# A change to a kernel

A Trainium2 kernel in Tile. Each change is traced through the code before it is run; then its result is given, and at the end why.

## The inputs

From the reference program:

~~~python
D_MODEL = 1024
BATCH = 1
SEQ = 512
DEPTH = 2
CTX_LEN = 256
GRID_W = 64
BLOCK_Q = 128
ROPE_THETA = 10000.0
EPS = 1e-6
GROUP_W = D_MODEL // 4
D_MIX = 4 * GROUP_W
POOL_WINDOWS = (2, 4, 8, 16)
POOL_GC = GROUP_W // len(POOL_WINDOWS)
GQA_HEADS = 4
GQA_KV_HEADS = 2
GQA_HD = GROUP_W // GQA_HEADS
HY_ORDER = 2
HY_C = GROUP_W
HY_BANDS = 8
HY_EMB = 1 + 2 * HY_BANDS
HY_FW = 64
HY_DIRS = 2
HY_DECAY_TARGET = 1e-2
HY_FAST_PCT = 0.3
HY_SLOW_PCT = 1.5
MLA_HEADS = 4
MLA_Q_RANK = D_MODEL // 4
MLA_KV_RANK = D_MODEL // 8
MLA_NOPE = GROUP_W // MLA_HEADS
MLA_ROPE = MLA_NOPE // 2
MLA_V = GROUP_W // MLA_HEADS
N_EXPERTS = 16
EC_CAPACITY = 2
EXPERT_FF = D_MODEL // 2
COL_SIZES = (GQA_KV_HEADS * GQA_HD, GQA_KV_HEADS * GQA_HD, MLA_KV_RANK, MLA_ROPE,
             GQA_HEADS * GQA_HD, MLA_Q_RANK, GROUP_W, (HY_ORDER + 1) * HY_C)
COL_SPLITS = tuple(sum(COL_SIZES[:i + 1]) for i in range(len(COL_SIZES) - 1))
IN_COLS = sum(COL_SIZES)
~~~

The reference program's inputs, by name, type and shape:

~~~text
x: float32 [1, 512, 1024]
c: float32 [1, 1024]
ctx: float32 [1, 256, 1024]
c_ctx: float32 [1024]
norm1_g: float32 [2, 1024]
norm2_g: float32 [2, 1024]
w_mod: float32 [2, 1024, 6144]
b_mod: float32 [2, 6144]
w_in: float32 [2, 1024, 1952]
w_out: float32 [2, 1024, 1024]
pool_w: float32 [2, 4, 64, 64]
pool_scale: float32 [2, 256]
gqa_qnorm_g: float32 [2, 64]
gqa_knorm_g: float32 [2, 64]
hy_conv_w: float32 [2, 3, 768]
hy_conv_b: float32 [2, 768]
hy_f_w1: float32 [2, 17, 64]
hy_f_b1: float32 [2, 64]
hy_f_w2: float32 [2, 64, 64]
hy_f_b2: float32 [2, 64]
hy_f_w3: float32 [2, 64, 1024]
hy_freq: float32 [2, 64]
hy_bias: float32 [2, 2, 256]
mla_cq_g: float32 [2, 256]
mla_w_uq: float32 [2, 256, 384]
mla_ckv_g: float32 [2, 128]
mla_w_ukv: float32 [2, 128, 512]
mla_qnorm_g: float32 [2, 96]
mla_knorm_g: float32 [2, 96]
router_w: float32 [2, 1024, 16]
exp_w_gate: float32 [2, 16, 1024, 512]
exp_w_up: float32 [2, 16, 1024, 512]
exp_w_down: float32 [2, 16, 512, 1024]
~~~

## The kernel

This version passes the check below. Parts that the changes do not touch are left out, as marked.

~~~python
import math
from contextlib import ExitStack
from itertools import chain
import numpy as np
import concourse.bass as bass
import concourse.tile as tile
from concourse import mybir
F32 = mybir.dt.float32
F32R = mybir.dt.float32r
U32 = mybir.dt.uint32
AF = mybir.ActivationFunctionType
OP = mybir.AluOpType
AX = mybir.AxisListType
D = 1024
SEQ = 512
CTX = 256
NT = SEQ + CTX
DEPTH = 2
EPS = 1e-6
N_EXP = 16
GRID_W = 64
GROUPS = [[(128, 256), (0, 128)], [(416, 672)], [(256, 416)], [(672, 928)], [(928, 1184)],
          [(1184, 1440)], [(1440, 1696)], [(1696, 1952)]]
GW = [sum(b - a for a, b in g) for g in GROUPS]
PADW = 816
def blocks_(a):
    k, n = a.shape
    return np.ascontiguousarray(a.reshape(k // 128, 128, n).transpose(1, 0, 2).reshape(128, -1)).astype(np.float32)
# ... lines 29 to 35 left out
    sel16 = (p[:, None] % 32 == np.arange(16)[None, :]).astype(f32)
# ... lines 37 to 39 left out
    def rope(width):
        m = width // 4
        inv = 10000.0 ** (-np.arange(m) / m)
        c, s = np.zeros((SEQ, width)), np.zeros((SEQ, width))
        for h in range(2):
            ang = (pos[h].astype(f32)[:, None] * inv.astype(f32)[None, :]).astype(f32).astype(np.float64)
            o = h * width // 2
            c[:, o:o + m], c[:, o + m:o + 2 * m] = np.cos(ang), np.cos(ang)
            s[:, o:o + m], s[:, o + m:o + 2 * m] = -np.sin(ang), np.sin(ang)
        return [a.reshape(4, 128, width).transpose(1, 0, 2).reshape(128, -1) for a in (c, s)]
# ... lines 50 to 89 left out
SMALL = dict(b_mod=48, norm1_g=8, norm2_g=8, pool_scale=2, conv_w=18, conv_b=6, hy_bias=4, cq_g=2, ckv_g=1)
SMALLW = dict(router=128, pool_w=256, w_uq=768, w_ukv=512)
def offsets(d):
    o, r = 0, {}
    for k, n in d.items():
        r[k] = (o, o + n)
        o += n
    return r, o
SO, SN = offsets(SMALL)
WO, WN = offsets(SMALLW)
# ... lines 100 to 104 left out
    def cols(v):
        return np.asarray(v).reshape(-1, 128).T
# ... lines 107 to 109 left out
    def kblocks(w):
        n = w.shape[-1]
        return np.ascontiguousarray(w.reshape(w.shape[0], 8, 128, n).transpose(0, 2, 1, 3)).reshape(w.shape[0], 128, 8 * n)
# ... lines 113 to 149 left out
    def __init__(self):
        self.active = []
    def add(self, gen):
        self.active.append(gen)
    def tick(self, n=1):
        for _ in range(n):
            for g in list(self.active):
                if next(g, self) is self:
                    self.active.remove(g)
    def drain(self):
        while self.active:
            self.tick()
class Block:
    RING = 3
    FLIGHT = 3
    def __init__(self, ctx, tc, I, out, dbg=None):
        self.ctx, self.tc, self.nc, self.I, self.out = ctx, tc, tc.nc, I, out
        self.dbg = dbg or {}
        nc = self.nc
        enter = ctx.enter_context
        self.const = enter(tc.tile_pool(name="const", bufs=1))
        self.work = enter(tc.tile_pool(name="work", bufs=2))
        self.ring = enter(tc.tile_pool(name="ring", bufs=self.RING))
        self.ps = enter(tc.tile_pool(name="ps", bufs=1, space=bass.MemoryType.PSUM))
        self.dram = enter(tc.tile_pool(name="dram", bufs=1, space=bass.MemoryType.DRAM))
        self.run()
    def pool(self, name, bufs=1, side=None):
        kw = {"side": side} if side else {}
        return self.tc.tile_pool(name=name, bufs=bufs, reuse_waits="tile", **kw)
    def ps1(self):
        return self.ps.tile([128, 512], F32, name="b1", tag="b1", bufs=4)
    def ps2(self):
        return self.ps.tile([128, 1024], F32, name="b2", tag="b2", bufs=2)
    def dump(self, key, ap, where=None):
        if key in self.dbg:
            o = self.dbg[key]
            self.nc.sync.dma_start(o if where is None else o[where], ap)
    def load(self, src, width=2048):
        t = self.ring.tile([128, 2048], F32, name="ringt", tag="ringt")
        self.nc.sync.dma_start(t[:, :width], src)
        return t
    def run(self):
        nc, I = self.nc, self.I
        c = self.const
        self.cst = c.tile([128, I["cst"].shape[1]], F32, name="cst")
# ... lines 195 to 197 left out
        self.sel16 = self.cst[:, 130:146]
# ... lines 199 to 209 left out
        self.ones = c.tile([128, 128], F32, name="ones")
        nc.vector.memset(self.ones, 1.0)
        self.eps = c.tile([128, 1], F32, name="eps")
        nc.vector.memset(self.eps, EPS)
        self.invn = c.tile([128, 9], F32, name="invn")
# ... lines 215 to 219 left out
        self.xs = [d.tile([n, D], F32, name=f"xs{i}") for i, n in enumerate((SEQ, CTX))]
        self.xh = [d.tile([n, D], F32, name=f"xh{i}") for i, n in enumerate((SEQ, CTX))]
        self.spec = {(l, s): d.tile([2, 128, 2 if s == "l" else 1, 2, 2, 256], F32, name=f"spec{l}{s}")
                     for l in range(2) for s in ("l", "c") if (l, s) != (1, "c")}
        self.sqn = {k: c.tile([128, 4], F32, name=f"sqn{k[0]}{k[1]}") for k in self.spec}
        self.mrow = [d.tile([48, 2, 128], F32, name=f"mrow{l}") for l in range(2)]
        cT = c.tile([128, 8, 2], F32, name="cT")
        nc.sync.dma_start(cT, I["cT"].rearrange("p (k s) -> p k s", s=2))
        self.scT = c.tile([128, 8, 32], F32, name="scT")
# ... lines 229 to 244 left out
    def load_small(self, l):
        nc, I, c = self.nc, self.I, self.const
        self.small[l] = c.tile([128, SN], F32, name="small", tag="small", bufs=2)
        nc.gpsimd.dma_start(self.small[l], I["small"][l])
    def sm(self, l, k):
        a, b = SO[k]
        return self.small[l][:, a:b]
    def modulation(self, l):
# ... lines 253 to 255 left out
        mod = self.const.tile([128, 96], F32, name="modT", tag="modT", bufs=2)
        self.modT[l] = mod
        bm = self.sm(l, "b_mod")
        for j in range(12):
# ... lines 260 to 266 left out
            part = self.work.tile([128, 512], F32, name="part", tag="part")
# ... lines 268 to 279 left out
        row = self.work.tile([96, 128], F32, name="mrow", tag="mrow", bufs=1)
# ... lines 281 to 283 left out
    def mod_cols(self, l, seg, s):
        return self.modT[l].rearrange("p (g k s) -> p g k s", g=6, s=2)[:, seg, :, s]
    def scale_shift(self, l, which):
        nc = self.nc
        A = self.const.tile([128, 2, 8], F32, name=f"A{which}", tag=f"A{which}", bufs=2)
        B = self.const.tile([128, 2, 8], F32, name=f"B{which}", tag=f"B{which}", bufs=2)
        g = self.sm(l, f"norm{which}_g")
        base = 3 * (which - 1)
        for s in range(2):
            nc.vector.scalar_tensor_tensor(A[:, s], self.mod_cols(l, base + 1, s), 1.0, g, op0=OP.add, op1=OP.mult)
            nc.vector.tensor_copy(B[:, s], self.mod_cols(l, base, s))
        return A, B
    def filter_loads(self, p):
        nc, I = self.nc, self.I
        self.feats = p.tile([17, NT], F32, name="feats")
        nc.scalar.dma_start(self.feats, I["feats"])
        self.fw = p.tile([128, 1283], F32, name="fsm")
        nc.scalar.dma_start(self.fw, I["fsm"])
        self.decay = p.tile([128, 6, 256], F32, name="decay")
        nc.scalar.dma_start(self.decay, I["decay"].rearrange("p (b c) -> p b c", c=256))
        self.tabs = {}
        for s, nb, n in (("l", 4, SEQ), ("c", 2, CTX)):
            self.tabs[s] = p.tile([128, 2, 2, nb // 2, n // 2], F32, name="fdft" + s)
            nc.scalar.dma_start(self.tabs[s], I["fdft" + s].rearrange("p (x r b f) -> p x r b f", x=2, r=2, b=nb // 2))
    def filter_mlp(self, p):
        nc, w = self.nc, self.fw
        sc = p.tile([128, 3], F32, name="fsc")
# ... lines 311 to 314 left out
        for st in range(2):
# ... lines 316 to 318 left out
            u = p.tile([128, NT], F32, name="fu", tag="fu")
            nc.scalar.activation(u, pt[:, :NT], AF.Identity, bias=sc[:, st:st + 1], scale=sc[:, 2:3])
            k = p.tile([128, NT], F32, name="fk", tag="fk")
            nc.vector.tensor_scalar(k, u, magic, magic, op0=OP.add, op1=OP.subtract)
            nc.vector.tensor_tensor(u, u, k, op=OP.subtract)
            h = p.tile([128, NT], F32, name="fh", tag="fh", bufs=2)
            nc.scalar.activation(h, u, AF.Sin, scale=6.283184)
            src, K = h, 128
        t = p.tile([128, 512], F32, name="fws", tag="fws")
# ... lines 328 to 333 left out
    def filters(self, p):
        hid, w3, decay, tabs = self.hid, self.w3, self.decay, self.tabs
        for l in range(DEPTH):
            for s, nb, n, o0 in (("l", 4, SEQ, 0), ("c", 2, CTX, 512)):
                if (l, s) not in self.spec:
                    continue
                self.filter_spectrum(p, hid[l][:, o0:o0 + n], w3[l], decay[:, (o0 // 128):(o0 // 128) + nb],
                                     tabs[s], nb, n, self.spec[l, s], self.sqn[l, s])
    def filter_spectrum(self, p, hid, w3, decay, tab, nb, n, spec, sqn):
        nc = self.nc
        EO = p.tile([128, 4, 1024], F32, name="fEO", tag="fEO", bufs=2)
        acc = p.tile([128, 1024], F32, name="facc", tag="facc", bufs=2)
        half = nb // 2
        for b in range(nb):
# ... lines 348 to 355 left out
            if not b:
                z = p.tile([1, 512], F32, name="fz", tag="fz")
# ... lines 358 to 360 left out
            dst = acc if not b else p.tile([128, 1024], F32, name="fs", tag="fs", bufs=1)
# ... lines 362 to 364 left out
        for f in range(half):
            for ri in range(2):
# ... lines 367 to 371 left out
                od = p.tile([128, 512], F32, name="fod", tag="fod", bufs=2)
                nc.scalar.activation(od, pa[:, 512:1024], AF.Copy)
                t = p.tile([128, 2, 2, 256], F32, name="fsp", tag="fsp", bufs=2)
# ... lines 375 to 385 left out
    def layer(self, l, mod, npg, xh):
# ... lines 387 to 392 left out
        self.smw = self.const.tile([128, WN], F32, name="smallw", tag="smallw")
# ... lines 394 to 403 left out
        def alloc(i, ks):
            p = otp[i].__enter__()
            for h in range(2):
                t = p.tile([128, len(ks), wid], F32R, name=f"oT{h}")
                for j, k in enumerate(ks):
                    self.oT[h][k] = t[:, j]
        alloc(0, (0, 1))
        with ExitStack() as rows_stack:
            with self.pool("hT", side="right") as hp:
                hT = [hp.tile([128, 8, NT], F32R, name=f"hT{i}") for i in range(2)]
# ... lines 414 to 416 left out
                G = rows.tile([128, 6, 512], F32, name="rowsG")
                MQ = rows.tile([128, 6, 384], F32, name="rowsMQ")
                MK = rows.tile([128, 6, 384], F32, name="rowsMK")
                MV = rows.tile([128, 6, 256], F32, name="rowsMV")
                self.G, self.MQ, self.MK, self.MV = G, MQ, MK, MV
                self.rsq = rows.tile([128, 6, 12], F32, name="rsq")
                cvg = self.pool("cv")
                cvp = cvg.__enter__()
                self.cv = cvp.tile([128, 6, wid], F32, name="cv")
                hyg = self.pool("hyt")
                hyt = hyg.__enter__().tile([128, 2048], F32, name="dftf")
# ... lines 428 to 439 left out
        with self.pool("ring2") as r2p:
# ... lines 441 to 444 left out
            self.xn = xp.tile([128, nb, D], F32, name="xn")
# ... lines 446 to 455 left out
    def xsrc(self, l):
        return [self.I["xin"][0:SEQ], self.I["xin"][SEQ:NT]] if l == 0 else self.xs
    def gain_tables(self, l):
        nc, c = self.nc, self.const
        gr = c.tile([128, 320], F32, name="gr", tag="gr")
        nc.gpsimd.dma_start(gr, self.I["gains"][l][None, :].to_broadcast([128, 320]))
        self.gr = gr
        self.tG = c.tile([128, 4, 2, 2, 64], F32, name="tG", tag="tG")
        self.tM = c.tile([128, 4, 2, 2, 32], F32, name="tM", tag="tM")
        for tab, rp, go, w in ((self.tG, self.ropeG, (0, 64), 64), (self.tM, self.ropeM, (128 + 64, 224 + 64), 32)):
# ... lines 466 to 474 left out
    def conv_tables(self, l, last):
        nc, c = self.nc, self.const
        self.cw, self.cb, self.hb = {}, {}, {}
        for s in ("l",) if last else ("l", "c"):
            q = self.sqn[l, s]
            rs = c.tile([128, 4], F32, name="rsn" + s, tag="rsn" + s)
            nc.vector.reciprocal(rs, q)
            w = c.tile([128, 3, 6], F32, name="cw" + s, tag="cw" + s)
            b = c.tile([128, 6], F32, name="cb" + s, tag="cb" + s)
            h = c.tile([128, 2, 2], F32, name="hb" + s, tag="hb" + s)
# ... lines 485 to 492 left out
    def split(self, hi, lo, src, eng="act"):
        nc = self.nc
        if eng == "act":
            nc.scalar.activation(hi, src, AF.Copy)
        else:
            nc.vector.tensor_copy(hi, src)
        nc.vector.tensor_tensor(lo, src, hi.bitcast(F32), op=OP.subtract)
    def rstd(self, out, ss, n):
        nc = self.nc
        nc.scalar.activation(out, ss, AF.Sqrt, bias=self.eps, scale=1.0 / n)
        nc.vector.reciprocal(out, out)
    def norm_load(self, l, p):
        nc = self.nc
        out = []
        for s, nb in ((0, 4), (1, 2)):
            for b in range(nb):
                x = p.tile([128, D], F32, name="xrow", tag="xrow", bufs=6)
                nc.gpsimd.dma_start(x, self.xsrc(l)[s][128 * b:128 * b + 128])
                j = p.tile([128, D], F32, name="junk", tag="junk", bufs=1)
                ss = self.work.tile([128, 1], F32, name="ss", tag="ss", bufs=4)
                nc.scalar.activation(j, x, AF.Square, accum_out=ss)
                r = self.work.tile([128, 1], F32, name="rs", tag="rs", bufs=4)
                self.rstd(r, ss, D)
                d = p.tile([128, 128], F32, name="diag", tag="diag", bufs=6)
# ... lines 517 to 520 left out
    def norm1(self, l, hT, xh, A1, B1):
        nc, p = self.nc, self.npool
        for s, b0, nb in ((0, 0, 4), (1, 4, 2)):
            o = 128 * b0
            w = 128 * nb
            for k in range(8):
# ... lines 527 to 533 left out
                h32 = p.tile([128, 512], F32, name="h32", tag="h32", bufs=3)
                nc.vector.tensor_scalar(h32[:, :w], pt[:, :w], a, b, op0=OP.mult, op1=OP.add)
                (nc.gpsimd if k % 2 else nc.vector).tensor_tensor(lo, h32[:, :w], hi.bitcast(F32), op=OP.subtract)
    def project_in(self, l, hT, last, side):
# ... lines 538 to 540 left out
        wp, rp = wpg.__enter__(), rpg.__enter__()
        def split_group(g):
            w = self.load(self.I[f"win{g}"][l], 8 * GW[g])
            n = GW[g]
            hi, lo = [], []
            for k in range(8):
                a = wp.tile([128, 256], F32R, name="whi", tag="whi", bufs=8)
                b = wp.tile([128, 256], F32R, name="wlo", tag="wlo", bufs=8)
                self.split(a[:, :n], b[:, :n], w[:, n * k:n * k + n])
                hi.append(a[:, :n])
                lo.append(b[:, :n])
            return hi, lo
        def tok_major(hi, lo, b, n):
            pt = self.ps1()
            t = slice(128 * b, 128 * b + 128)
            for k in range(8):
                nc.tensor.matmul(pt[:, :n], hT[0][:, k, t], hi[k], start=k == 0, stop=False)
                nc.tensor.matmul(pt[:, :n], hT[0][:, k, t], lo[k], start=False, stop=False)
                nc.tensor.matmul(pt[:, :n], hT[1][:, k, t], hi[k], start=False, stop=k == 7)
            return pt
        def col_major(hi, lo, c, ctx):
            pt = self.ps2()
            cs = slice(128 * c, 128 * c + 128)
            for k in range(8):
                for w, h, first, end in ((hi, 0, True, False), (lo, 0, False, False), (hi, 1, False, True)):
                    for a, b in ((0, 512), (512, 768)) if ctx else ((0, 512),):
                        nc.tensor.matmul(pt[:, a:b], w[k][:, cs], hT[h][:, k, a:b],
                                         start=first and k == 0, stop=end and k == 7)
            return pt
        blocks = list(range(6))
        qblocks = list(range(4)) if last else blocks
        pipe = Pipe()
        order = [2, 3, 0, 1]
        w = {order[0]: split_group(order[0])}
        for x, g in enumerate(order):
            hi, lo = w.pop(g)
            todo = qblocks if g == 3 else blocks
            for b in todo:
# ... lines 579 to 583 left out
                else:
                    pt = tok_major(hi, lo, b, n)
                    if g == 2 or g == 3:
                        raw = rp.tile([128, 256], F32, name="raw", tag="raw", bufs=3)
# ... lines 588 to 600 left out
        up = self.up = upg.__enter__().tile([128, 2, PADW], F32, name="up")
# ... lines 602 to 627 left out
    def rope_add(self, p, dst, src, tab, b, heads, m, tag):
        nc = self.nc
        w = 4 * m
        C = tab[0][:, None, :].to_broadcast([128, heads, w])
        t = p.tile([128, heads, w], F32, name="rt" + tag, tag="rt" + tag, bufs=2)
# ... lines 633 to 641 left out
    def gqa_rows(self, l, p, b, has_q):
# ... lines 643 to 645 left out
        X = self.G[:, b, 128:512].rearrange("p (h d) -> p h d", d=64)
        sq = p.tile([128, 6, 64], F32, name="sqg", tag="sqg", bufs=1)
        nc.scalar.activation(sq[:, :nh], X[:, :nh], AF.Square)
        rs = self.rsq[:, b, 0:nh]
        nc.vector.tensor_reduce(rs, sq[:, :nh], axis=AX.X, op=OP.add)
        self.rstd(rs, rs, 64)
        K = X[:, 0:2]
        nc.vector.tensor_tensor(K, K, rs[:, 0:2][:, :, None].to_broadcast([128, 2, 64]), op=OP.mult)
        for i, (h0, h1) in enumerate(((0, 2), (2, 6))):
            if i and not has_q:
                continue
            Y = X[:, h0:h1]
# ... lines 658 to 664 left out
    def low_rank(self, l, p, raw, parts, gain, n):
        nc = self.nc
        st = self.work.tile([128, 2], F32, name="mst", tag="mst", bufs=4)
        jk = p.tile([128, 256], F32, name="mjk", tag="mjk", bufs=1)
# ... lines 669 to 671 left out
        rr = self.work.tile([128, 1], F32, name="mrr", tag="mrr", bufs=4)
        self.rstd(rr, st[:, 0:1], n)
        yield
        pt = self.ps1()
# ... lines 676 to 678 left out
        xT = p.tile([128, 2, 128], F32, name="mxT", tag="mxT", bufs=2)
# ... lines 680 to 683 left out
    def mla_k_rows(self, l, p, b, raw):
        nc = self.nc
        st, rr, xT = yield from self.low_rank(l, p, raw, ((0, 128), (128, 160)), self.sm(l, "ckv_g"), 128)
# ... lines 687 to 689 left out
        K = self.MK[:, b].rearrange("p (h d) -> p h d", h=4)
# ... lines 691 to 693 left out
        sq = p.tile([128, 4, 96], F32, name="sqm", tag="sqm", bufs=1)
        nc.scalar.activation(sq[:, :, 0:64], K[:, :, 0:64], AF.Square)
        rk = self.work.tile([128, 4], F32, name="mrk", tag="mrk", bufs=2)
# ... lines 697 to 702 left out
        kr = p.tile([128, 1, 32], F32, name="mkr", tag="mkr", bufs=2)
# ... lines 704 to 710 left out
    def mla_q_rows(self, l, p, b, raw):
        nc = self.nc
        st, rr, xT = yield from self.low_rank(l, p, raw, ((0, 256),), self.sm(l, "cq_g"), 256)
# ... lines 714 to 717 left out
        Q = self.MQ[:, b].rearrange("p (h d) -> p h d", h=4)
        nc.scalar.activation(self.MQ[:, b], pq[:, :384], AF.Copy, scale=rr)
        sq = p.tile([128, 4, 96], F32, name="sqm", tag="sqm", bufs=1)
        nc.scalar.activation(sq, Q, AF.Square)
        rs = self.rsq[:, b, 6:10]
        nc.vector.tensor_reduce(rs, sq, axis=AX.X, op=OP.add)
# ... lines 724 to 754 left out
        def step(new=None):
            queue.insert(0, new)
            for g in queue:
                if g is not None:
                    next(g, None)
            del queue[2:]
            side.tick()
# ... lines 762 to 770 left out
    def attend(self, p, kind, pair, i, ks, qs):
# ... lines 772 to 774 left out
        P = {h: self.probs(p, kind, qs[h], ks[h], i, kb, self.rsq[:, i, (2 if kind == "g" else 6) + h:][:, 0:1])
# ... lines 776 to 788 left out
    def t_raw(self, srcs, w):
        pt = self.ps1()
        for i, s in enumerate(srcs):
            self.nc.tensor.transpose(pt[:w, 128 * i:128 * i + 128], s, self.ident)
        return pt
    def t_pair(self, p, srcs, mode):
        tag, n = ("qop", 1) if mode == "stack" else ("kop", 2)
        out = [[p.tile([128, NT], F32R, name=tag, tag=tag, bufs=8 if tag == "kop" else 7) for _ in range(n)] for h in range(2)]
# ... lines 797 to 811 left out
    def t_in(self, p, srcs, tag):
        out = [p.tile([128, NT], F32R, name=tag, tag=tag, bufs=8 if tag == "kop" else 7) for _ in range(2)]
        for x in range(0, len(srcs), 3):
            part = srcs[x:x + 3]
            pt = self.t_raw(part, 96)
            c = slice(128 * x, 128 * x + 128 * len(part))
            self.split(out[0][:96, c], out[1][:96, c], pt[:96, :128 * len(part)])
            yield
        return out
    def probs(self, p, kind, q, k, i, kb, scale):
        nc = self.nc
        k0, n = 128 * kb[0], 128 * len(kb)
        S = self.ps2()
        c = slice(128 * i, 128 * i + 128)
        K = 128 if kind == "g" else 96
# ... lines 827 to 831 left out
        nm = self.work.tile([128, 1], F32, name="nm", tag="nm", bufs=6)
        nc.vector.tensor_reduce(nm, S[:, :n], axis=AX.X, op=OP.max, negate=True)
        nc.vector.tensor_tensor(nm, nm, scale, op=OP.mult)
        P = p.tile([128, NT], F32, name="P", tag="P", bufs=4)
        sm = self.work.tile([128, 1], F32, name="sm", tag="sm", bufs=6)
# ... lines 837 to 843 left out
    def probs_t(self, p, P, nk):
        nc = self.nc
        PT = p.tile([128, 6, 128], F32, name="PT", tag="PT", bufs=4)
# ... lines 847 to 857 left out
    def hyena(self, l, p, fwd, last, side):
        nc = self.nc
        chains = []
        for s, nb, n, o0 in (("l", 2, SEQ, 0), ("c", 1, CTX, 512)):
# ... lines 862 to 865 left out
            for d in range(2):
                t = fwd
                if d or nb == 1:
                    t = p.tile([128, 4 * nb * m], F32, name=f"dft{s}{d}", tag=f"dft{s}{d}")
# ... lines 870 to 873 left out
        pipe = Pipe()
# ... lines 875 to 880 left out
    def hyena_both(self, halves):
        for a in halves:
            yield from self.hyena_chain(*a)
    def hyena_chain(self, p, l, s, nb, n, o0, c, tab):
# ... lines 885 to 888 left out
        T = lambda name, shape, bufs=1: p.tile(shape, F32, name=name + k, tag=name + k, bufs=bufs)
        src = self.cv[:, c, o0:o0 + n]
        for o in range(2):
            F = T("F", [128, nb, 2, 2, 128])
            nc.sync.dma_start(F.rearrange("p f r t c -> p (f r t) c"),
                              self.spec[l, s][o, :, :, :, :, 128 * c:128 * c + 128].rearrange("p f r t c -> p (f r t) c"))
            A, B = F[:, :, 0], F[:, :, 1]
# ... lines 896 to 911 left out
            od = T("za", [128, nb, 2, 128], 2)
            nc.scalar.activation(od, pz[:, :, :, 1], AF.Copy)
            Z = T("Z", [128, 2, nb, 2, 128])
            for r in range(2):
# ... lines 916 to 918 left out
            Y = T("Y", [128, 2, nb, 2, 128])
            Q = T("Q", [128, 2, nb, 2, 128])
            nc.gpsimd.tensor_tensor(Q[:, 0], Zs, B, op=OP.mult)
            nc.vector.tensor_tensor(Y[:, 0], Zr, A, op=OP.mult)
            nc.gpsimd.tensor_tensor(Q[:, 1], Zs, A, op=OP.mult)
            nc.vector.tensor_tensor(Y[:, 1], Zr, B, op=OP.mult)
            nc.vector.tensor_tensor(Y[:, 0], Y[:, 0], Q[:, 0], op=OP.subtract)
            nc.vector.tensor_tensor(Y[:, 1], Y[:, 1], Q[:, 1], op=OP.add)
            U = T("Z", [128, nb, 2, 2, 128])
# ... lines 928 to 931 left out
            yield
            py = self.ps1()[:, :2 * m].rearrange("p (x t) -> p x t", x=2)
            for x in range(2):
                for f in range(nb):
# ... lines 936 to 947 left out
    def multipool(self, l, p, last):
        nc = self.nc
        u = self.up
        W = PADW
        add = lambda o, a, b: nc.gpsimd.tensor_tensor(o, a, b, op=OP.add)
        pw = self.smw[:, WO["pool_w"][0]:WO["pool_w"][1]].rearrange("p (c e) -> p c e", c=2)
        sc = self.sm(l, "pool_scale")
        for c in range(2):
            F = p.tile([128, W], F32, name="pF", tag="pF")
            T = p.tile([128, W], F32, name="pT", tag="pT")
            nc.gpsimd.memset(F, 0.0)
            lo, hi = slice(0, 64), slice(64, 128)
            if c == 0:
# ... lines 961 to 963 left out
            else:
                T2 = p.tile([128, W], F32, name="pT2", tag="pT2")
# ... lines 966 to 970 left out
            for e, o in enumerate((16, 520, 544, 792)):
                nc.gpsimd.tensor_tensor(F[:, o:o + 8], F[:, o:o + 8], self.edges[:, c, e], op=OP.mult)
            nc.vector.scalar_tensor_tensor(F, F, self.winv[:, c:c + 1], u[:, c], op0=OP.mult, op1=OP.subtract)
            yield
            pt = self.ps2()
            w = 512 if last else 768
            nc.tensor.matmul(pt[:, 0:512], pw[:, c], F[:, 16:528], start=True, stop=True)
            if not last:
                nc.tensor.matmul(pt[:, 512:768], pw[:, c], F[:, 544:800], start=True, stop=True)
            hi_, lo_ = self.oT[0][c][:, :w], self.oT[1][c][:, :w]
            nc.scalar.activation(hi_, pt[:, :w], AF.Copy, scale=sc[:, c:c + 1])
            nc.vector.scalar_tensor_tensor(lo_, pt[:, :w], sc[:, c:c + 1], hi_.bitcast(F32), op0=OP.mult, op1=OP.subtract)
    def project_out(self, l, wp, rp, xsrc, last, A2, B2):
        nc = self.nc
        oT = self.oT
        nb = 4 if last else 6
# ... lines 987 to 989 left out
        for s in range(1 if last else 2):
            t = wp.tile([128, 8, 128], F32, name=f"gB{s}")
            nc.sync.dma_start(t, self.mrow[l][16:24, s, :][None].to_broadcast([128, 8, 128]))
            gB.append(t.rearrange("p k d -> p (k d)"))
            for b in range(4) if not s else range(2):
                nc.sync.dma_start(self.xn[:, 4 * s + b], xsrc[s][128 * b:128 * b + 128])
        streams = [0] if last else [1, 0]
        R = {s: self.route_tables(rp, s, A2, B2) for s in streams}
        self.ss = rp.tile([128, nb, 4], F32, name="ss2")
        self.rs2 = rp.tile([128, nb], F32, name="rs2")
        pipe = Pipe()
        sel = {}
        for g in range(4):
            w = ws[g]
            if g < 2:
                ws.append(load(g + 2))
            hi, lo = [], []
            for k in range(8):
                a = wp.tile([128, 256], F32R, name="whi", tag="whi", bufs=12)
                b = wp.tile([128, 256], F32R, name="wlo", tag="wlo", bufs=12)
                self.split(a, b, w[:, 256 * k:256 * k + 256])
                hi.append(a)
                lo.append(b)
            cs = slice(256 * g, 256 * g + 256)
            for s in streams:
                for b in range(4 * s, 4 if not s else 6):
                    t = slice(128 * b, 128 * b + 128)
                    pt = self.ps1()
                    for k in range(8):
                        nc.tensor.matmul(pt[:, :256], oT[0][k][:, t], hi[k], start=k == 0, stop=False)
                        nc.tensor.matmul(pt[:, :256], oT[0][k][:, t], lo[k], start=False, stop=False)
                        nc.tensor.matmul(pt[:, :256], oT[1][k][:, t], hi[k], start=False, stop=k == 7)
                    m = wp.tile([128, 256], F32, name="mixed", tag="mixed", bufs=3)
                    nc.vector.tensor_tensor(m, pt[:, :256], gB[s][:, cs], op=OP.mult)
                    nc.vector.tensor_tensor(self.xn[:, b, cs], self.xn[:, b, cs], m, op=OP.add)
                    pipe.add(self.route_part(l, rp, s, b, g, R[s]["xT"]))
                    pipe.tick()
                pipe.add(self.route_logits(rp, s, g, R[s]))
                if g == 3:
                    pipe.add(self.route_stream(l, rp, s, R[s], sel))
        pipe.drain()
        return [sel[s] for s in sorted(streams)]
    def route_tables(self, p, s, A2, B2):
        nc = self.nc
        wr = self.smw[:, 0:128].rearrange("p (k e) -> p k e", k=8)
        wa = p.tile([128, 8, 16], F32, name=f"wa{s}")
        nc.gpsimd.tensor_tensor(wa, wr, A2[:, s][:, :, None].to_broadcast([128, 8, 16]), op=OP.mult)
        pb = self.ps1()
        for k in range(8):
            nc.tensor.matmul(pb[:, :16], B2[:, s, k:k + 1].to_broadcast([128, 128]), wr[:, k], start=k == 0, stop=k == 7)
        rb = p.tile([128, 16], F32, name=f"rb{s}")
        nc.vector.tensor_copy(rb, pb[:, :16])
        lg = p.tile([128, 2, 2, 16], F32, name=f"lg{s}")
        return dict(wa=wa, rb=rb, lg=lg, xT=[])
    def route_part(self, l, p, s, b, g, xT):
        nc = self.nc
        x = self.xn[:, b, 256 * g:256 * g + 256]
        j = p.tile([128, 256], F32, name="sqj", tag="sqj", bufs=1)
        nc.scalar.activation(j, x, AF.Square, accum_out=self.ss[:, b, g:g + 1])
        if g == 3:
            dst = self.xs[s] if l < DEPTH - 1 else self.out
            i = b - 4 * s
            nc.scalar.dma_start(dst[128 * i:128 * i + 128], self.xn[:, b])
        yield
        pt = self.ps1()
        for k in range(2):
            nc.tensor.transpose(pt[:, 128 * k:128 * k + 128], x[:, 128 * k:128 * k + 128], self.ident)
        t = p.tile([128, 256], F32, name="xT", tag="xT", bufs=8)
        if b % 2:
            nc.vector.tensor_copy(t, pt[:, :256])
        else:
            nc.scalar.activation(t, pt[:, :256], AF.Copy)
        xT.append(t)
        if g == 3:
            i = b - 4 * s
            rs = self.rs2[:, b:b + 1]
            nc.vector.tensor_reduce(rs, self.ss[:, b], axis=AX.X, op=OP.add)
            self.rstd(rs, rs, D)
            yield
            xh = p.tile([128, D], F32, name="xh", tag="xh", bufs=3)
            nc.vector.tensor_scalar(xh, self.xn[:, b], rs, None, op0=OP.mult)
            nc.sync.dma_start(self.xh[s][128 * i:128 * i + 128], xh)
    def route_logits(self, p, s, g, R):
        nc = self.nc
        nb = 2 if s else 4
        yield
        yield
        pl = self.ps1()
        for i in range(nb):
            t = R["xT"].pop(0)
            for k in range(2):
                nc.tensor.matmul(pl[:, 16 * i:16 * i + 16], t[:, 128 * k:128 * k + 128], R["wa"][:, 2 * g + k],
                                 start=k == 0, stop=k == 1)
        lg = R["lg"][:, :nb // 2].rearrange("p j h e -> p h j e")
        v = pl[:, :16 * nb].rearrange("p (h j e) -> p h j e", h=2, e=16)
        if not g:
            nc.vector.tensor_copy(lg, v)
        else:
            nc.vector.tensor_tensor(lg, lg, v, op=OP.add)
    def route_stream(self, l, p, s, R, sel):
        nc = self.nc
        nb = 2 if s else 4
        rs = self.rs2[:, 4 * s:4 * s + nb]
        yield
        yield
        yield
        if not s:
            e = self.work.tile([128, 1], F32, name="expw", tag="expw", bufs=1)
            nc.scalar.activation(e, self.eps, AF.Exp)
        lg = R["lg"][:, :nb // 2]
        nc.vector.tensor_tensor(lg, lg, rs.rearrange("p (h j) -> p j h", h=2)[:, :, :, None].to_broadcast([128, nb // 2, 2, 16]),
                                op=OP.mult)
        nc.vector.tensor_tensor(lg, lg, R["rb"][:, None, None, :].to_broadcast([128, nb // 2, 2, 16]), op=OP.add)
        sel[s] = yield from self.route(l, p, s, R["lg"])
    def route(self, l, p, s, lg):
        nc = self.nc
        nj, cap = (2, 64) if s == 0 else (1, 32)
        rep, n = 128 // cap, 128 * nj
        L = lg[:, :nj]
        if s in (0, 1):
            for h in range(2):
                for j in range(nj):
                    self.dump(f"lg{l}{s}", L[:, j, h], (slice(None), nj * h + j))
        mx = p.tile([128, 2, 2], F32, name="mx", tag="mx", bufs=2)[:, :nj]
        bc = mx[:, :, :, None].to_broadcast([128, nj, 2, 16])
        nc.vector.tensor_reduce(mx, L, axis=AX.X, op=OP.max)
        nc.vector.tensor_tensor(L, L, bc, op=OP.subtract)
        nc.scalar.activation(L, L, AF.Exp)
        nc.vector.tensor_reduce(mx, L, axis=AX.X, op=OP.add)
        nc.vector.reciprocal(mx, mx)
        nc.vector.tensor_tensor(L, L, bc, op=OP.mult)
        yield
        pa = self.ps1()
        for j in range(nj):
            nc.tensor.transpose(pa[:32, 128 * j:128 * j + 128], L[:, j].rearrange("p h e -> p (h e)"), self.ident)
        W = [p.tile([32, 256], F32, name=f"tk{i}", tag=f"tk{i}", bufs=2)[:, :n] for i in range(2)]
        nc.vector.tensor_copy(W[0], pa[:32, :n])
        vals = p.tile([32, 128], F32, name="vals", tag="vals", bufs=2)
        idx = p.tile([32, 64], U32, name="idx", tag="idx", bufs=2)
        idf = p.tile([32, 128], F32, name="idf", tag="idf", bufs=2)
# ... lines 1130 to 1136 left out
        nc.vector.tensor_copy(vals[:, cap:].rearrange("e (r c) -> e r c", c=cap),
                              vals[:, None, :cap].to_broadcast([32, rep - 1, cap]))
        nc.vector.tensor_copy(idf.rearrange("e (r c) -> e r c", c=cap), idx[:, None, :cap].to_broadcast([32, rep, cap]))
        nc.vector.tensor_scalar(idf, idf, self.half[:32, s:s + 1], None, op0=OP.add)
        yield
        yield
        pv = self.ps1()
        nc.tensor.transpose(pv[:, 0:32], vals, self.ident[:32, :32])
        nc.tensor.transpose(pv[:, 32:64], idf, self.ident[:32, :32])
        tv = p.tile([128, 2, 2, 16], F32, name="tv", tag="tv", bufs=2)
        nc.vector.tensor_copy(tv.rearrange("p a h e -> p (a h e)"), pv[:, 0:64])
        yield
        pf = self.ps1()
        for a in range(2):
            nc.tensor.matmul(pf[:, 16 * a:16 * a + 16], self.flip[s], tv[:cap, a, 1], start=True, stop=True)
        ti = self.const.tile([128, 2, 16], F32, name=f"ti{s}", tag=f"ti{s}", bufs=1)
        m = p.tile([128, 16], F32, name="mm", tag="mm", bufs=2)
        nc.vector.tensor_tensor(m, tv[:, 0, 0], pf[:, 0:16], op=OP.is_ge)
        nc.vector.tensor_tensor(ti[:, 0], tv[:, 0, 0], pf[:, 0:16], op=OP.max)
        d = p.tile([128, 16], F32, name="md", tag="md", bufs=2)
# ... lines 1157 to 1159 left out
        gidx = self.const.tile([128, 8], U32, name=f"gidx{s}", tag=f"gidx{s}", bufs=1)
# ... lines 1161 to 1163 left out
        sidx = self.const.tile([128, 16], U32, name=f"sidx{s}", tag=f"sidx{s}", bufs=1)
        nc.vector.tensor_scalar(sidx, ti[:, 1], float(rep), self.off[:, s:s + 1], op0=OP.mult, op1=OP.add)
        return dict(gate=ti[:, 0], sidx=sidx, gidx=gidx, cap=cap, rep=rep, s=s)
    def moe(self, l, p, sel, A2, B2, last, rings):
        nc, tc = self.nc, self.tc
# ... lines 1169 to 1171 left out
        I = self.I
# ... lines 1173 to 1175 left out
        W = {}
        ahead = iter(enumerate(chunks))
        flight = []
        def load(n):
            for _ in range(n):
                i, (key, src) = next(ahead, (0, (None, None)))
                if key is not None:
                    rp, tag, bufs = slots[i % len(slots)]
                    W[key] = rp.tile([128, 2048], F32, name=tag, tag=tag, bufs=bufs)
                    d = nc.sync.dma_start(W[key], src)
                    if len(flight) >= self.FLIGHT:
                        tc.add_manual_dep(d.ins, flight[-self.FLIGHT], mybir.DependencyInfo(
                            mybir.DependencyClass.Sync, mybir.DependencyReason.DATA), reason="few loads in flight")
                    flight.append(d.ins.name)
        load(len(slots))
        G2 = p.tile([128, 4, 128], F32, name="G2")
        for q in range(2):
            nc.gpsimd.dma_start(G2[64 * q:64 * q + 64], self.mrow[l][40 + 4 * q:44 + 4 * q, 0][None].to_broadcast([64, 4, 128]))
        if not last:
            G2c = p.tile([128, 2, 128], F32, name="G2c")
            for q in range(4):
                nc.gpsimd.dma_start(G2c[32 * q:32 * q + 32],
                                  self.mrow[l][40 + 2 * q:42 + 2 * q, 1][None].to_broadcast([32, 2, 128]))
        def gather(S, g):
            s = S["s"]
            raw = p.tile([128, D], F32, name=f"graw{s}", tag=f"graw{s}", bufs=2)
            nc.gpsimd.indirect_dma_start(out=raw, out_offset=None, in_=self.xh[s],
                                         in_offset=bass.IndirectOffsetOnAxis(ap=S["gidx"][:, g:g + 1], axis=0))
            pt = self.ps2()
            for k in range(8):
                nc.tensor.transpose(pt[:, 128 * k:128 * k + 128], raw[:, 128 * k:128 * k + 128], self.ident)
            t = p.tile([128, 8, 128], F32, name=f"xg{s}", tag=f"xg{s}", bufs=2)
            for k in range(8):
                src = pt[:, 128 * k:128 * k + 128]
                if k % 2:
                    nc.vector.tensor_scalar(t[:, k], src, A2[:, s, k:k + 1], B2[:, s, k:k + 1], op0=OP.mult, op1=OP.add)
                else:
                    nc.scalar.activation(t[:, k], src, AF.Identity, bias=B2[:, s, k:k + 1], scale=A2[:, s, k:k + 1])
            xg[s, g] = t
        def scatter(S, e, py, n, gain, dst):
            y = p.tile([128, n], F32, name=f"y{S['s']}", tag=f"y{S['s']}", bufs=6)
            nc.vector.scalar_tensor_tensor(y, py[:, :n], S["gate"][:, e:e + 1], gain.rearrange("p k d -> p (k d)"),
                                           op0=OP.mult, op1=OP.mult)
            nc.gpsimd.indirect_dma_start(
                out=dst.rearrange("t (h d) -> (t h) d", h=D // n),
                out_offset=bass.IndirectOffsetOnAxis(ap=S["sidx"][:, e:e + 1], axis=0), in_=y, in_offset=None,
                compute_op=OP.add)
        def glu(pa, n, tag):
            sg = p.tile([64, 512], F32, name="sg", tag="sg", bufs=2)
            nc.scalar.activation(sg[:, :n], pa[0:64, :n], AF.Silu)
            h = p.tile([64, n], F32, name="h" + tag, tag="h" + tag, bufs=2)
            nc.vector.tensor_tensor(h, pa[64:128, :n], sg[:, :n], op=OP.mult)
            return h
        def expert(e):
            wg, wu, wd = [[W.pop((e, m, i)) for i in range(2)] for m in "gud"]
            X = xg[0, e // 2]
            o = 64 * (e % 2)
            pa = self.ps1()
            for k in range(8):
                if last and k == 4:
                    yield
                c = slice(512 * (k % 4), 512 * (k % 4) + 512)
                for j, (w, h) in enumerate(((wg, 0), (wg, 1), (wu, 0), (wu, 1))):
                    nc.tensor.matmul(pa[32 * j:32 * j + 32], X[:, k, o + 32 * h:o + 32 * h + 32], w[k // 4][:, c],
                                     start=k == 0, stop=k == 7, tile_position=(0, 32 * j))
            h = glu(pa, 512, "l")
            if not last:
                yield
                Xc = xg[1, e // 4]
# ... lines 1245 to 1264 left out
            hT = p.tile([128, nh, 64], F32, name="hTm", tag="hTm", bufs=2)
# ... lines 1266 to 1294 left out
def body(tc, I, out, dbg=None):
    with ExitStack() as ctx:
        Block(ctx, tc, I, out, dbg)
def kernel(**inputs):
    import concourse.bacc as bacc
    from concourse.bass_utils import run_bass_kernel_spmd
    arrays = layout(inputs)
    nc = bacc.Bacc("TRN2", target_bir_lowering=False, num_devices=1)
    I = {k: nc.dram_tensor(k, v.shape, mybir.dt.from_np(v.dtype), kind="ExternalInput").ap() for k, v in arrays.items()}
    out = nc.dram_tensor("out_0_dram", (SEQ, D), F32, kind="ExternalOutput").ap()
    with tile.TileContext(nc, schedule_with_timeline_sim=True) as tc:
        body(tc, I, out)
    r = run_bass_kernel_spmd(nc, [arrays], core_ids=[0])
    return r.results[0]["out_0_dram"].reshape(1, SEQ, D)
~~~

## The check

Each version is built for the chip and then run in the instruction-level simulator with its race detector on. The run must end, and the outputs must be finite and agree with the reference within bounds. A version can fail by a data race, a semaphore race, a deadlock, NaN or inf, wrong values, a read of memory that it has not written, or a refusal by the build. The simulator fills memory that was never written with NaN and refuses most reads of bytes that still belong to an earlier tile. Tile gives a tile its slot at its first write; tiles of one tag take their slots in the order in which the code first writes them, while other ready work may be reordered; a deadlock over slots is found when the kernel is built.

## Change 1, to the kernel above

~~~diff
--- before.py
+++ after.py
@@ -1022,70 +1022,84 @@
                     m = wp.tile([128, 256], F32, name="mixed", tag="mixed", bufs=3)
                     nc.vector.tensor_tensor(m, pt[:, :256], gB[s][:, cs], op=OP.mult)
                     nc.vector.tensor_tensor(self.xn[:, b, cs], self.xn[:, b, cs], m, op=OP.add)
-                    pipe.add(self.route_part(l, rp, s, b, g, R[s]["xT"]))
+                    pipe.add(self.route_part(l, rp, s, b, g, R[s]))
                     pipe.tick()
-                pipe.add(self.route_logits(rp, s, g, R[s]))
-                if g == 3:
+                if g < 3:
+                    pipe.add(self.route_logits(rp, s, g, R[s]))
+                else:
                     pipe.add(self.route_stream(l, rp, s, R[s], sel))
         pipe.drain()
         return [sel[s] for s in sorted(streams)]
     def route_tables(self, p, s, A2, B2):
         nc = self.nc
         wr = self.smw[:, 0:128].rearrange("p (k e) -> p k e", k=8)
-        wa = p.tile([128, 8, 16], F32, name=f"wa{s}")
-        nc.gpsimd.tensor_tensor(wa, wr, A2[:, s][:, :, None].to_broadcast([128, 8, 16]), op=OP.mult)
+        wa = p.tile([128, 8, 32], F32, name=f"wa{s}")
+        nc.gpsimd.memset(wa, 0.0)
+        nc.gpsimd.tensor_tensor(wa[:, :, 0:16], wr, A2[:, s][:, :, None].to_broadcast([128, 8, 16]), op=OP.mult)
         pb = self.ps1()
         for k in range(8):
             nc.tensor.matmul(pb[:, :16], B2[:, s, k:k + 1].to_broadcast([128, 128]), wr[:, k], start=k == 0, stop=k == 7)
         rb = p.tile([128, 16], F32, name=f"rb{s}")
         nc.vector.tensor_copy(rb, pb[:, :16])
         lg = p.tile([128, 2, 2, 16], F32, name=f"lg{s}")
-        return dict(wa=wa, rb=rb, lg=lg, xT=[])
-    def route_part(self, l, p, s, b, g, xT):
-        nc = self.nc
+        return dict(wa=wa, rb=rb, lg=lg)
+    def route_part(self, l, p, s, b, g, R):
+        nc = self.nc
+        i = b - 4 * s
         x = self.xn[:, b, 256 * g:256 * g + 256]
         j = p.tile([128, 256], F32, name="sqj", tag="sqj", bufs=1)
         nc.scalar.activation(j, x, AF.Square, accum_out=self.ss[:, b, g:g + 1])
         if g == 3:
             dst = self.xs[s] if l < DEPTH - 1 else self.out
-            i = b - 4 * s
             nc.scalar.dma_start(dst[128 * i:128 * i + 128], self.xn[:, b])
         yield
         pt = self.ps1()
         for k in range(2):
             nc.tensor.transpose(pt[:, 128 * k:128 * k + 128], x[:, 128 * k:128 * k + 128], self.ident)
-        t = p.tile([128, 256], F32, name="xT", tag="xT", bufs=8)
+        if not i:
+            R["xT"] = p.tile([128, 2, 256 if s else 512], F32, name=f"xT{s}", tag=f"xT{s}", bufs=2)
+        t = R["xT"][:, :, 128 * i:128 * i + 128]
+        v = pt[:, :256].rearrange("p (k t) -> p k t", k=2)
         if b % 2:
-            nc.vector.tensor_copy(t, pt[:, :256])
+            nc.vector.tensor_copy(t, v)
         else:
-            nc.scalar.activation(t, pt[:, :256], AF.Copy)
-        xT.append(t)
-        if g == 3:
-            i = b - 4 * s
-            rs = self.rs2[:, b:b + 1]
-            nc.vector.tensor_reduce(rs, self.ss[:, b], axis=AX.X, op=OP.add)
-            self.rstd(rs, rs, D)
-            yield
-            xh = p.tile([128, D], F32, name="xh", tag="xh", bufs=3)
-            nc.vector.tensor_scalar(xh, self.xn[:, b], rs, None, op0=OP.mult)
-            nc.sync.dma_start(self.xh[s][128 * i:128 * i + 128], xh)
+            nc.scalar.activation(t, v, AF.Copy)
+        if g < 3:
+            return
+        rs = self.rs2[:, b:b + 1]
+        nc.vector.tensor_reduce(rs, self.ss[:, b], axis=AX.X, op=OP.add)
+        self.rstd(rs, rs, D)
+        yield
+        pl = self.ps1()
+        for k in range(2):
+            nc.tensor.matmul(pl[:, 0:16], t[:, k], R["wa"][:, 6 + k, 0:16], start=k == 0, stop=k == 1)
+        h, j = (i // 2, i % 2) if not s else (i, 0)
+        nc.vector.tensor_tensor(R["lg"][:, j, h], R["lg"][:, j, h], pl[:, 0:16], op=OP.add)
+        xh = p.tile([128, D], F32, name="xh", tag="xh", bufs=2)
+        nc.vector.tensor_scalar(xh, self.xn[:, b], rs, None, op0=OP.mult)
+        nc.sync.dma_start(self.xh[s][128 * i:128 * i + 128], xh)
     def route_logits(self, p, s, g, R):
         nc = self.nc
         nb = 2 if s else 4
-        yield
-        yield
-        pl = self.ps1()
+        n = 128 * nb
+        yield
+        if not g:
+            R["pl"] = self.ps2()
+        for k in range(2):
+            c = 2 * g + k
+            j = c % 4
+            nc.tensor.matmul(R["pl"][32 * j:32 * j + 32, :n], R["wa"][:, c], R["xT"][:, k], start=c < 4, stop=c in (2, 3, 4, 5),
+                             tile_position=(0, 32 * j))
+        if g < 2:
+            return
+        part = p.tile([128, 512], F32, name="lpart", tag="lpart", bufs=1)[:, :n]
+        nc.scalar.activation(part, R["pl"][:, :n], AF.Copy)
+        yield
+        pg = self.ps1()
         for i in range(nb):
-            t = R["xT"].pop(0)
-            for k in range(2):
-                nc.tensor.matmul(pl[:, 16 * i:16 * i + 16], t[:, 128 * k:128 * k + 128], R["wa"][:, 2 * g + k],
-                                 start=k == 0, stop=k == 1)
-        lg = R["lg"][:, :nb // 2].rearrange("p j h e -> p h j e")
-        v = pl[:, :16 * nb].rearrange("p (h j e) -> p h j e", h=2, e=16)
-        if not g:
-            nc.vector.tensor_copy(lg, v)
-        else:
-            nc.vector.tensor_tensor(lg, lg, v, op=OP.add)
+            nc.tensor.matmul(pg[:, 16 * i:16 * i + 16], part[:, 128 * i:128 * i + 128], self.sel16, start=True, stop=True)
+        nc.vector.tensor_copy(R["lg"][:, :nb // 2].rearrange("p j h e -> p h j e"),
+                              pg[:, :16 * nb].rearrange("p (h j e) -> p h j e", h=2, e=16))
     def route_stream(self, l, p, s, R, sel):
         nc = self.nc
         nb = 2 if s else 4
@@ -1122,7 +1136,7 @@
         pa = self.ps1()
         for j in range(nj):
             nc.tensor.transpose(pa[:32, 128 * j:128 * j + 128], L[:, j].rearrange("p h e -> p (h e)"), self.ident)
-        W = [p.tile([32, 256], F32, name=f"tk{i}", tag=f"tk{i}", bufs=2)[:, :n] for i in range(2)]
+        W = [p.tile([32, 256], F32, name=f"tk{i}", tag=f"tk{i}", bufs=1)[:, :n] for i in range(2)]
         nc.vector.tensor_copy(W[0], pa[:32, :n])
         vals = p.tile([32, 128], F32, name="vals", tag="vals", bufs=2)
         idx = p.tile([32, 64], U32, name="idx", tag="idx", bufs=2)
~~~

### Trace

1. Hunks in order.
- `project_out`: `route_part` gets `R[s]`. `route_logits` is added only for g = 0, 1, 2, and g = 3 adds only `route_stream`.
- `route_tables`: `wa` becomes [128, 8, 32], zeroed and then half filled, both on GpSimd. The `xT` list leaves the dict.
- `route_part`: `xT{s}` [128, 2, 512 or 256] with bufs 2 replaces `xT` bufs 8. For g = 3 it adds a `ps1` matmul pair and an add into `lg`. `xh` bufs go 3 to 2.
- `route_logits`: `R["pl"] = self.ps2()` is held from g = 0 to g = 2, written in four column tiles, copied to `lpart`, then folded with `sel16` into a `ps1` tile and `lg`.
- `route`: `tk0`, `tk1` bufs go 2 to 1.

2. Does `wa` hold written data in all 32 columns? `nc.gpsimd.memset(wa, 0.0)` covers everything, then columns 0:16 are overwritten. Both are SBUF operations on one engine over the same partitions, and each Q7 core serves its own 16 partitions. Tile also records the overlap. Columns 16:32 stay 0.0, so nothing unwritten reaches the array.

3. Timing of the generators, non-last layer, streams [1, 0]. `tick` runs the active list in order of addition. Part (s=1, b=5, g) does its Square in its own tick. `route_logits(1, g)` is added afterwards. T1 (b=0): part b=5 transposes and copies into `xT1`; logits reaches its yield. T2 (b=1): logits runs its two matmuls, with both halves of `xT1` already traced as written. The next stream-1 part of g+1 comes after b=2 and b=3, so `R["xT"]` is not rebound early. For stream 0, T1 and T2 are the ticks of b=4 and b=5 of g+1, again before b=0 of g+1.

4. Last layer, streams [0]: is `R["xT"]` rebound before logits reads it? T1 is b=0 of g+1 (Square only). At T2 both `route_logits(g)` and the second phase of part b=0 run. Logits was added first, so it reads the old tile, then `if not i: R["xT"] = p.tile(...)` rebinds. Blocks 1 to 3 pick up the new tile on later ticks. The order of the list closes this one by a single place.

5. Tile `xT{s}` extents. Stream 0: i = 0..3 writes columns 0:512. Stream 1: i = 0, 1 writes 0:256, and n = 256. Logits reads `R["xT"][:, k]` of exactly n columns. `v` is [128, 2, 128] like `t`. For g = 3, `t` stays a local view, so a rebinding cannot move it. With bufs 2, g = 2 needs g = 0 released, whose readers were traced earlier: no cycle.

6. PSUM group flags. c = 2g + k: g=0 gives c=0,1 (j=0,1, start); g=1 gives c=2,3 (j=2,3, start and stop); g=2 gives c=4,5 (j=0,1, start False, stop True). Output is 32 partitions by 512 fp32 = 2048 bytes, one bank of the two-bank `b2` tile. Does the start at c=1, 2 or 3 erase an open sum at j=0? The Trainium skill's page "PSUM — Partial Sum Buffer" puts the clearing at bank times the 32-partition quadrants written, so partitions 32, 64 and 96 leave partitions 0:32 alone. Chunks 0 and 4 add in quadrant 0, 1 and 5 in quadrant 1, and 2 and 3 stand alone. All 128 partitions are written because M = 32 everywhere.

7. Do the column tiles conflict with one another? All use row 0 with K = 128. That same page lets different column tiles access one bank and forbids only different row tiles. Output start partition 32j matches `tile_position=(0, 32 * j)`, moving width 512 is legal, and stationary `wa[:, c]` is [128, 32].

8. Could holding two `b2` tiles deadlock? Stream 1 takes one at g=0, stream 0 the other. The tag has bufs 2. In the printed lines of `project_out`, `route_part`, `route_stream` and `route`, every other PSUM tile is `ps1`. `gather` in `moe` is traced after `pipe.drain()`, when both `pl` have had their final read by the ScalarE copy. Lines 987-989 and 1130-1136 are left out. Releasing `pl` needs `lpart`, `xT` and `wa`, none of which waits on a later `b2` tile.

9. `ps1` pressure, bufs 4: each new user writes and evacuates within one phase (`pl[:, 0:16]`, `pg`). No `ps1` tile stays open over another's first write with a dependency backward.

10. Fold: `part` is [128, n] fully written by ScalarE from one PSUM bank, after the matmuls by tracked dependency. `pg[:, 16i:16i+16]` = part block transposed times `sel16`, where `p % 32 == e` for e < 16. That sums the four quadrants, covering chunks 0 to 5. Successive start flags in one bank clear bits only, and each of these groups is a single matmul, so its data survives.

11. Chunks 6 and 7: `t[:, k]` against `wa[:, 6 + k, 0:16]` gives [128 tokens, 16]. Index check: `pg` uses i = 2h + j for stream 0 and i = h for stream 1; the new line uses `(i // 2, i % 2)` and `(i, 0)`. They match. The `tensor_tensor` add has one SBUF and one PSUM input, legal for VectorE.

12. Is `lg` written before the first add? Last layer: `route_logits(g=2)` does its third phase at T3 (tick b=2 of g=3). Part b=0 of g=3 has phases at T1, T2, T3, so its add is also at T3, but logits precedes it in the list. Non-last stream 0: `lg` at T3 (b=0), add at T5. Stream 1: `lg` at b=2 of the previous group, adds later. Every block is covered.

13. `route_stream` multiplies `lg` by `rs` on its fourth tick; the last part's add falls on the second after it is added. Sum first, scale after, bias last, as the algebra needs.

14. `tk` bufs 1: stream 1 first writes `tk0` on its fifth tick, stream 0 four ticks later. The rounds at 1130-1136 are left out. Stream 1's reads depend on nothing of stream 0's route, so a wait for its release can end. `lpart` bufs 1 and `xh` bufs 2 similarly wait only for an earlier fold or store.

15. Space, per partition: `xT` 8192 to 8192 + 4096 bytes, `wa` +1024, `lpart` +2048, `xh` -4096, `tk` -2048. Net +1024 bytes in a non-last layer. The full total cannot be formed from printed lines.

16. Precision: operands stay F32 throughout, with only the summation order of eight chunks altered. The top-k choice would move only for near-equal scores.

17. Forecast: no fault follows from the printed lines. The riskiest access is the last layer's reuse of `R["xT"]` and `lg` in the same tick as the logits; `for g in list(self.active)`, with logits added first, closes it. The remaining doubts are the 1 KiB growth and the hidden lines.

Verdict before the run: it passes the check (chance of passing: 85 in 100).

### Result

The version passed the check.

## Why change 1 passed

A near version read memory that it had not written, or went out of bounds:

~~~text
RuntimeError: Attempt to read data for sbuf tensor xT0_12252 (id: 1701) accessed memory that's potentially conflicting with
  - kop_10736 (line 796, 
~~~

From that version to this one:

~~~diff
--- before.py
+++ after.py
@@ -1084,5 +1084,4 @@
         n = 128 * nb
         yield
-        yield
         if not g:
             R["pl"] = self.ps2()
~~~

The place where this could most easily break is the last layer, where `streams` is `[0]` and `R["xT"]` is rebound soon after each group. Let T1 be the tick of b=0 in group g+1. `route_logits(g)` was added after b=3 of g, so it takes its single opening `yield` at T1 and runs its matmuls at T2. The new group's b=0 part squares at T1 and rebinds `R["xT"]` at T2. `for g in list(self.active)` visits the older logits generator first, so it still reads the old, full tile.

The near version has a second opening `yield`, which moves the matmuls to T3. By then `R["xT"]` names the new tile. Only columns 0:128 of each half are traced as written, since b=1 runs its second phase later in that same tick. The matmul reads `R["xT"][:, k]` over n = 512 columns. That fits the message: a read of an `xT0` tile meets bytes that still belong to `kop`. With two streams, T3 still precedes the rebind, so likely only the last layer fails.

The deciding rule comes from the code: a generator looks up `R["xT"]` when it runs, not when it is added. The check's rule on an earlier tile's bytes turns the mistake into a refusal.

On a chip. No chip run of this version is shown, and a pass in the simulator leaves that open.

The trace in hindsight. Step 4 decided it: at T2 the logits read comes before `R["xT"] = p.tile(...)`, a margin of one place in the list, which is exactly the margin that the near version loses. Step 12 found the same margin for `lg` at T3. Recounted, step 15's net growth is 1024 bytes and step 13's add precedes the multiply by two ticks. Step 8 rested partly on left-out lines of `project_out` and `route`, step 14 on the left-out top-k rounds, and step 15 could form no full total. The pass settles those doubts for the build and the simulator: the held `b2` tiles, the single `tk` buffers and the space all went through.

To carry over. When generators share a tile through a dict entry that is rebound for each group, count the ticks of reader and rebinder for every stream list, the single-stream case included, and check list order where both fall on one tick.
